# A change to a kernel

A Trainium2 kernel in raw Bass. Each change is traced through the code before it is run; then its result is given, and at the end why.

## The inputs

From the reference program:

~~~python
D_MODEL = 1024
BATCH = 1
SEQ = 1024
DEPTH = 1
DEC_BATCH = 8
DEC_SEQ = 4
PAST_LEN = 4096
PAGE_SIZE = 128
HEAD_DIM = 64
ATT_HEADS = 8
ATT_KV_HEADS = 2
ATT_REP = ATT_HEADS // ATT_KV_HEADS
CMP_BLOCK = 32
CMP_STRIDE = 16
CMP_HIDDEN = 64
SEL_BLOCK = 64
SEL_TOPN = 16
WINDOW = 512
SEL_Q_BLOCK = 64
WIN_Q_BLOCK = 128
N_BUCKETS = 32
MAX_DISTANCE = 128
SSD_HEADS = 8
SSD_HEAD_DIM = 64
SSD_GROUPS = 2
SSD_REP = SSD_HEADS // SSD_GROUPS
SSD_STATE = 64
SSD_CONV = 4
SSD_CHUNK = 128
D_ATT = ATT_HEADS * HEAD_DIM
D_SSD = SSD_HEADS * SSD_HEAD_DIM
D_MIX = D_ATT + D_SSD
D_KV = ATT_KV_HEADS * HEAD_DIM
D_CONV = D_SSD + 2 * SSD_GROUPS * SSD_STATE
D_FF = ((8 * D_MODEL // 3 + 255) // 256) * 256
OFF_KV = D_ATT
OFF_GATE = OFF_KV + 6 * D_KV
OFF_Z = OFF_GATE + 3 * ATT_HEADS
OFF_XBC = OFF_Z + D_SSD
OFF_DT = OFF_XBC + D_CONV
D_IN = OFF_DT + SSD_HEADS
RMS_EPS = 1e-6
SEL_FORCE = 1e30
kernel_name = 'hymba_nsa_ssd_step'
~~~

The reference program's inputs, by name, type and shape:

~~~text
x_prompt: float32 [1, 1024, 1024]
x_sample: float32 [8, 4, 1024]
cache_k_cmp: float32 [1, 320, 128, 2, 64]
cache_v_cmp: float32 [1, 320, 128, 2, 64]
cache_k_sel: float32 [1, 320, 128, 2, 64]
cache_v_sel: float32 [1, 320, 128, 2, 64]
cache_k_win: float32 [1, 8, 512, 2, 64]
cache_v_win: float32 [1, 8, 512, 2, 64]
state_conv: float32 [1, 8, 3, 768]
state_ssm: float32 [1, 8, 8, 64, 64]
page_table: int32 [8, 32]
norm_mix: float32 [1, 1024]
w_in: float32 [1, 1024, 2592]
q_norm: float32 [1, 64]
k_norm: float32 [1, 64]
cmp_pe: float32 [1, 2, 32, 64]
cmp_w1: float32 [1, 2, 32, 64, 64]
cmp_w2: float32 [1, 2, 64, 64]
rel_bias: float32 [32, 8]
conv_w: float32 [1, 4, 768]
conv_b: float32 [1, 768]
dt_bias: float32 [1, 8]
a_log: float32 [1, 8]
d_skip: float32 [1, 8]
ssd_norm: float32 [1, 512]
w_out: float32 [1, 1024, 1024]
norm_ffn: float32 [1, 1024]
w_gate: float32 [1, 1024, 2816]
w_up: float32 [1, 1024, 2816]
w_down: float32 [1, 2816, 1024]
~~~

## The kernel

This version passes the check below. Parts that the changes do not touch are left out, as marked.

~~~python
import math
from collections import deque, namedtuple
from contextlib import ExitStack, contextmanager
import numpy as np
import concourse.bass as bass
from concourse import mybir
from concourse.alu_op_type import AluOpType as ALU
ACT = mybir.ActivationFunctionType
AX = mybir.AxisListType
F32 = mybir.dt.float32
U32 = mybir.dt.uint32
I32 = mybir.dt.int32
P = 128
DM, SEQ, DB, DS, PAST, PAGE = 1024, 1024, 8, 4, 4096, 128
HD, NH, NG, REP = 64, 8, 2, 4
CSTRIDE, CHID, SELB, TOPN, WIN = 16, 64, 64, 15, 512
NBUCK, MAXDIST = 32, 128
DKV = NG * HD
# ... lines 19 to 27 left out
NT = SEQ // P
# ... lines 29 to 38 left out
def _shape_constants():
# ... lines 40 to 42 left out
    parts = {
# ... lines 44 to 60 left out
    at, out = 0, []
# ... lines 62 to 90 left out
def stage(nc, names):
    with ExitStack() as ctx:
        found = {}
        nums = []
        for name in names.split():
            count = 1
            if "*" in name:
                name, count = name.split("*")
            sems = [ctx.enter_context(nc.semaphore(f"{name}_{i}")) for i in range(int(count))]
            nums += [x.num for x in sems]
            found[name] = sems[0] if count == 1 else sems
        yield named(**found)
        with nc.Block() as block:
            @block.sync
            def _(sp):
                nums.sort()
                first = 0
                for i in range(1, len(nums) + 1):
                    if i == len(nums) or nums[i] != nums[i - 1] + 1:
                        sp.sem_clear(range(nums[first], nums[i - 1] + 1))
                        first = i
class Chain:
    def __init__(self, engine, sem):
        self.engine, self.sem, self.n = engine, sem, 0
# ... lines 115 to 126 left out
CONV, ROWS, ZGATE, NORM, SMALL = "conv", "rows", "z", "norm", "small"
# ... lines 128 to 142 left out
        at = (g * REP + 2 * rp) * BCOPIES * BIASW + 127 - p0
        sp.dma_start(m.table[p0:p0 + BCOPIES, k % 2, :, SEQ - 256:SEQ],
                     bass.AP(m.negbias_dram.tensor, at, [[BIASW - 1, BCOPIES], [BCOPIES * BIASW, 2], [1, 256]])).then_inc(sem, 16)
def stage_project(nc, io, m):
# ... lines 147 to 154 left out
    by_act = [kind[b] == CONV for b, p in items]
# ... lines 156 to 204 left out
    N_CMP = SEQ // CSTRIDE
# ... lines 206 to 237 left out
    FIRST_WIN = (SEQ - WIN) // P
# ... lines 239 to 242 left out
    with stage(nc, "x_loaded*3 raw_landed*3 first_landed*3 w_first w_hi w_ready x_root x_scaled x_turned u_whole u_hi u_ready projected taken_a "
# ... lines 244 to 255 left out
        def taken(engine, i):
            engine.wait_ge(s.taken_a if by_act[i] else s.taken_v, taken_before[i])
# ... lines 258 to 267 left out
        def load_parameters(sp):
            for dst, src, sem in (
# ... lines 270 to 277 left out
                sp.dma_start(dst, src, allow_slow_non_contiguous=True).then_inc(sem, 16)
        N_PARAMS = 11
        with nc.Block() as block:
            @block.sync
            def _(sp):
# ... lines 283 to 296 left out
                def store_back(b, i):
# ... lines 298 to 310 left out
                    if which in (4, 5):
# ... lines 312 to 314 left out
                        dst = out_tiles(prompt_out[which])[:, lo - FIRST_WIN:hi - FIRST_WIN, :]
                    else:
                        dst = out_tiles(prompt_out[which])[:, lo:hi, :]
                    sp.dma_start(dst, src[:, lo:hi, :] if which in (3, 5) else stage_rows[:, 0:hi - lo, :]).then_inc(sem, 16)
                def window_caches():
                    flat = lambda o: o.rearrange("o b t g d -> (o b) t (g d)")
                    for dst, old in ((io.s_k_win, io.cache_k_win), (io.s_v_win, io.cache_v_win)):
                        sp.dma_start(flat(dst)[:, 0:WIN - DS, :], flat(old)[:, DS:WIN, :]).then_inc(s.kept, 16)
# ... lines 323 to 380 left out
                for dst, new in ((io.s_k_win, io.kw_new), (io.s_v_win, io.vw_new)):
                    sp.dma_start(flat(dst)[:, WIN - DS:WIN, :], new.rearrange("(b t) c -> b t c", b=DB)).then_inc(s.kept, 16)
# ... lines 383 to 386 left out
            def _(pe):
# ... lines 388 to 411 left out
                def head_sums(i):
# ... lines 413 to 416 left out
                    else:
                        pe.wait_ge(s.taken_cmp, 2)
# ... lines 419 to 440 left out
                def compress(kv):
# ... lines 442 to 445 left out
                    else:
                        pe.wait_ge(s.taken_cmp, 1)
# ... lines 448 to 463 left out
                def turn_kc():
                    pe.wait_ge(s.kc_normed, 1)
                    nc.tensor.transpose(SIDE[:, 0:N_CMP], kc[:, :], c("ident")[0:N_CMP, 0:N_CMP]).then_inc(s.kc_turned, 1)
# ... lines 467 to 527 left out
            def _(act):
# ... lines 529 to 535 left out
                def u_hi(j):
                    for h in range(2):
                        act.wait_ge(s.u_whole, 2 * j + h + 1)
                        nc.scalar.activation(u[:, HI, 4 * h:4 * h + 4, j * P:j * P + rows[j]],
                                             ut_of(j)[:, 4 * h:4 * h + 4, 0:rows[j]], ACT.Copy).then_inc(s.u_hi, 1)
                def w_hi(b, half):
                    q = 2 * b + half
                    before = 0 if q < RAW_RING else RAW_RING + q % RAW_RING
                    act.wait_ge(landed(q), 16 * sum(len(blocks[y // 2][2]) for y in range(before if before else q, q + 1, RAW_RING)))
# ... lines 545 to 547 left out
                    nc.scalar.activation(wp[:, b % W_RING, HI, 4 * half:4 * half + 4, 0:width],
                                         raw_of(q)[:, :, 0:width], ACT.Copy).then_inc(s.w_hi, 1)
                def take_conv(i):
# ... lines 551 to 556 left out
                    if p < 2:
                        nc.scalar.activation(ev[:, slot_of[b], lo:lo + PIECE], bank[:, 0:PIECE], ACT.Copy).then_inc(s.taken_a, 1)
                        return
                    nc.scalar.activation(ev[:, slot_of[b], lo:lo + PROMPT_END], bank[:, 0:PROMPT_END], ACT.Copy)
                    nc.scalar.activation(raws[:, b, :, 3:3 + DS], bank[:, PROMPT_END:PIECE].rearrange(
                        "p (b t) -> p b t", b=DB), ACT.Copy).then_inc(s.taken_a, 1)
# ... lines 563 to 595 left out
                def keys_hi(b):
# ... lines 597 to 601 left out
                    nc.scalar.activation(m.kd[64:P, br, 1, :], src[64:P, :], ACT.Copy, scale=-1.0).then_inc(s.keys_hi, 1)
                    nc.scalar.activation(m.kd[0:64, br, 1, :], src[64:P, :], ACT.Copy, scale=-1.0).then_inc(s.keys_split, 1)
# ... lines 604 to 609 left out
                def copy_back(b, i):
# ... lines 611 to 628 left out
                    else:
                        q = n_stage[b, i]
                        if q >= 2:
                            act.wait_ge(s.stored[q % 2], 16 * sum(1 for y in range(q % 2, q - 1, 2) if not
# ... lines 633 to 636 left out
                for dst, src in ((gain_rows[0:KT, :], io.norm_mix.rearrange("o (c p) -> (o c) p", p=P)),
                                 *[(gain_rows[KT + i:KT + i + 1, h * HD:(h + 1) * HD], g) for i, g in
                                   enumerate((io.q_norm, io.k_norm)) for h in range(2)]):
                    act.dma_start(dst, src).then_inc(s.gains_in, 16)
# ... lines 641 to 661 left out
                for i, (b, p) in enumerate(items):
# ... lines 663 to 673 left out
                    if b == FIRST_NORM and p == 0:
                        nc.scalar.activation(st[:, 2:4], st[:, 0:2], ACT.Sqrt, scale=1.0 / HD,
                                             bias=c("eps")[0:N_CMP, :]).then_inc(s.kc_root, 1)
# ... lines 677 to 697 left out
            def _(pool):
                def w_lo(b):
                    width = sum(y[1] for y in blocks[b][2])
# ... lines 701 to 706 left out
                        nc.gpsimd.tensor_tensor(low, raw_of(q)[:, :, 0:width],
                                                wp[:, b % W_RING, HI, 4 * half:4 * half + 4, 0:width].bitcast(F32),
                                                ALU.subtract).then_inc(s.w_ready, 1)
                def keep_tail(b):
                    pool.wait_ge(s.tapped, b + 1)
                    nc.gpsimd.tensor_copy(tail[:, b, 24:27], ev[:, slot_of[b], 3 + SEQ - 3:3 + SEQ])
# ... lines 713 to 718 stand in the diff
                y.then_inc(s.padded, 1)
                for b in range(1, W_RING):
                    w_lo(b)
                for b in range(W_RING, len(blocks)):
                    if b - W_RING < 6:
                        keep_tail(b - W_RING)
                    w_lo(b)
            @block.vector
            def _(dve):
                chain = Chain(dve, s.dve_c)
# ... lines 729 to 754 left out
                def taps(b):
                    dve.wait_ge(s.tapped, b + 1)
                    slot = ev[:, slot_of[b], :]
                    small = m.xc[:, b, SEQ:TOK].rearrange("p (b t) -> p b t", b=DB)
                    for k in range(1, 4):
                        y = nc.vector.scalar_tensor_tensor(m.xc[:, b, 0:SEQ], slot[:, k:k + SEQ], m.convw[:, k, b:b + 1],
                                                           m.xc[:, b, 0:SEQ], ALU.mult, ALU.add)
# ... lines 762 to 784 left out
                def put_pe(kv):
                    b = CMP_BLOCKS[kv]
                    dve.wait_ge(s.turned_back, n_back[b, 2] + 1)
                    nc.vector.tensor_copy(ev[:, slot_of[b], 3 + SEQ:3 + TOK], pe_T[:, kv, :]).then_inc(s.pe_put, 1)
                def add_halves(kv):
# ... lines 790 to 792 left out
                    for rows_ in (slice(0, CHID), slice(CHID, P)):
                        nc.vector.tensor_tensor(m.cmp_pre[rows_, kv:kv + 1], SUMS[0:CHID, kv * P + N_CMP:kv * P + N_CMP + 1],
                                                up[:, kv, 0, N_CMP + 1:N_CMP + 2], ALU.add)
                    for g in range(NG):
                        y = nc.vector.tensor_tensor(up[:, kv, g, 0:N_CMP - 1], up[:, kv, g, 1:N_CMP],
                                                    (SUMS, SIDE)[g][0:CHID, kv * P:kv * P + N_CMP - 1], ALU.add)
                    y.then_inc(s.added, 1)
                def take_compressed(kv):
# ... lines 801 to 807 stand in the diff
                    nc.vector.tensor_reduce(st[:, 0:2], sqc[:, :].rearrange("p (g d) -> p g d", g=NG), AX.X,
                                            ALU.add).then_inc(s.taken_cmp, 1)
                def norm_kc():
                    dve.wait_ge(s.kc_root, 1)
                    dve.wait_ge(m.params_in, 16 * N_PARAMS)
                    chain(nc.vector.reciprocal(st[:, 2:4], st[:, 2:4]))
                    k3 = kc[:, :].rearrange("p (g d) -> p g d", g=NG)
                    chain(nc.vector.tensor_tensor(k3, k3, st[:, 2:4].unsqueeze(2).broadcast_to([N_CMP, NG, HD]), ALU.mult))
                    nc.vector.tensor_tensor(k3, k3, m.kn[0:N_CMP, :].unsqueeze(1).broadcast_to([N_CMP, NG, HD]),
                                            ALU.mult).then_inc(s.kc_normed, 1)
                def take_kc():
                    dve.wait_ge(s.kc_turned, 1)
                    minus = lambda dst, src: nc.vector.tensor_scalar(dst, src, -1.0, None, ALU.mult)
                    minus(m.kcd[0:64, 0, :], SIDE[0:64, 0:N_CMP])
                    minus(m.kcd[0:64, 1, :], SIDE[64:P, 0:N_CMP])
                    minus(m.kcd[64:P, 0, :], SIDE[0:64, 0:N_CMP])
                    chain(minus(m.kcd[64:P, 1, :], SIDE[64:P, 0:N_CMP]))
                    minus(low_kc[64:P, 0, :], SIDE[0:64, 0:N_CMP])
                    chain(minus(low_kc[64:P, 1, :], SIDE[64:P, 0:N_CMP]))
                    nc.vector.tensor_tensor(m.kcd[64:P, :, :], low_kc[64:P, :, :], m.kcd[64:P, :, :].bitcast(F32), ALU.subtract)
                def keys_lo(b):
                    br, src = blocks[b][1] // 2 - 1, ev[:, slot_of[b], 3:3 + SEQ]
# ... lines 830 to 855 left out
                def normed(i):
# ... lines 857 to 881 left out
                    if p == 2:
                        dve.wait_ge(s.taken_v, taken_before[i])
                        dst = m.ksTs if which == 2 else m.kwTs
                        nc.vector.tensor_copy(dst[:, :], ev[:, slot_of[b], 3 + SEQ:3 + TOK]).then_inc(s.keys_done, 1)
# ... lines 886 to 953 left out
    sb = Region(nc, m.work_end, m.mix_start)
# ... lines 955 to 959 left out
def stage_ssd(nc, io, m):
    c = m.c
    sb = Region(nc, m.qT_start, m.work_end - (RING - EARLY) * HW_ * 4)
# ... lines 963 to 1004 left out
    with stage(nc, "cmp_loaded padded zeroed db_ready sums_ready sums_taken ex_ready s0_turned s0_taken cm_ready cpad_ready diag_ready bm_ready "
# ... lines 1006 to 1008 left out
        with nc.Block() as block:
# ... lines 1010 to 1122 left out
            def _(act):
# ... lines 1124 to 1139 left out
                def take_out(b):
                    act.wait_ge(s.turned_out, b + 1)
                    nc.scalar.activation(hout[:, b, :, :, :].rearrange("p i g n -> p (i g n)"), m.bank[TURN][:, 0:256],
                                         ACT.Copy).then_inc(s.out_taken, 1)
# ... lines 1144 to 1147 left out
                act.wait_ge(s.zeroed, 1)
# ... lines 1149 to 1159 left out
            def _(pool):
# ... lines 1161 to 1167 left out
                def to_end(i):
# ... lines 1169 to 1172 left out
                    dst = xes[:, :] if i == 0 else xe[:, i % 2, :]
# ... lines 1174 to 1183 left out
                nc.gpsimd.memset(states[:, 0, :], 0.0).then_inc(s.zeroed, 1)
# ... lines 1185 to 1196 left out
            def _(dve):
                chain = Chain(dve, s.dve_c)
                def prologue():
# ... lines 1200 to 1217 left out
                    dve.wait_ge(s.zeroed, 1)
# ... lines 1219 to 1309 left out
                    sp.dma_start(hd(io.p_ssm)[:, 0, i, :], hout[:, DB, i % 2, i // 2, :]).then_inc(m.ssd_stored, 16)
                sp.wait_ge(s.cmp_loaded, 16 * 4)
W_OUT_EARLY, SPLIT_BY_POOL = KT // 2, (1, 3)
SUBS = PAGE // CSTRIDE
CW = CSTRIDE * DKV
def stage_prompt_attention(nc, io, m):
# ... lines 1316 to 1325 stand in the diff
    negmax = sb("neg_max", [P, U, 2, 3])
    sums = sb("row_sums", [P, U, 2, 3])
# ... lines 1328 to 1334 stand in the diff
    def pt_slot(F):
# ... lines 1336 to 1353 stand in the diff
        n = len(fills(u))
        return range(n * i // 4, n * (i + 1) // 4)
    def halves(n):
        return [(a, min(a + 512, n)) for a in range(0, n, 512)]
    def cmp_at(n):
        return 1024 * (n % 2) + 704
    weighed_at, turned_at, pending = {}, {}, deque()
    for u in range(U + BEHIND):
        for i in range(4):
            for f in share(u - BEHIND, i) if u >= BEHIND else ():
                pending.append((u - BEHIND, f))
            weighed_at[u, i] = []
            if len(pending) >= LAG + TOGETHER_P or (u, i) == (U + BEHIND - 1, 3):
                while len(pending) > (LAG if (u, i) != (U + BEHIND - 1, 3) else 0):
                    weighed_at[u, i].append(pending.popleft())
    ends_at = {step: [v for v, f in weighed_at[step] if f == len(fills(v)) - 1] for step in weighed_at}
    burst_end = {v: first_fill[weighed_at[step][-1][0]] + weighed_at[step][-1][1] + 1 for step in ends_at for v in ends_at[step]}
# ... lines 1371 to 1377 stand in the diff
            @block.sync
            def _(sp):
                def gates_by_row():
                    sp.wait_ge(s.gates_out, 16)
                    for b in range(DB):
                        for g in range(NG):
                            src = bass.AP(io.gate_dram.tensor, b * DS * 3 * NH + g * 3 * REP, [[3 * NH, DS], [3, REP], [1, 3]])
                            p0 = (b % B4) * 32 + g * 16
                            sp.dma_start(m.gate_rows[p0:p0 + 16, b // B4, :], src).then_inc(s.gates_in, 16)
                def sample_bias_tables(p0):
                    for q in range(DS):
                        sp.dma_start(m.srow[p0 + q * REP:p0 + (q + 1) * REP, :],
                                     bass.AP(m.bias_dram.tensor, (p0 // 16) % NG * REP * BCOPIES * BIASW + 127 - q,
                                             [[BCOPIES * BIASW, REP], [1, 132]])).then_inc(s.tables, 16)
                sp.dma_start(io.gate_dram, m.gates[0:NS, NT, :]).then_inc(s.gates_out, 16)
                for u in range(Q_RAW, U):
                    sp.wait_ge(s.q_split, u - Q_RAW + 1)
                    for half in range(2):
                        double_queries(sp, m, u, half).then_inc(s.q_loaded[u % Q_RAW], 16)
                    for k in range(2, len(HEAD_PAIRS)):
                        if u == 8 * (k - 1) + 5:
                            sp.wait_ge(s.prepared, 32 * (k - 1))
                            load_table(sp, m, k, s.table_in[k - 2])
# ... lines 1401 to 1408 left out
                sp.wait_ge(s.tables, 16 * 32)
                sp.wait_ge(s.gates_in, 16 * DB * NG)
            @block.tensor
            def _(pe):
                def scores(u, i):
                    t, g, rp = units[u]
                    n, branch = 4 * u + i, i // 2
                    pe.wait_ge(s.q_split, u + 1)
                    if n >= 2:
                        pe.wait_ge(s.prepared, n - 1)
                    keys = keys_of(t, branch)
                    lo = (t + 1) * P - keys
                    parts = [(m.bank[2 * (n % 2) + h][:, 0:b - a], m.kd[:, branch, g, lo + a:lo + b])
                             for h, (a, b) in enumerate(halves(keys))]
                    if branch == 1:
                        at = cmp_at(n)
                        parts.append((m.psum[:, at:at + cmp_keys(t) + 1], m.kcd[:, g, 0:cmp_keys(t) + 1]))
                    for out, k in parts:
                        for part in (HI, LO):
                            mm = nc.tensor.matmul(out, qs[:, u % Q_UNITS, part, i % 2, :], k, start=part == HI, stop=part == LO)
                    mm.then_inc(s.scored, 1)
                def turn(v, f):
                    t, g, rp = units[v]
                    F = first_fill[v] + f
                    if F >= 3:
                        copied(pe, F - 3)
                    for k, (br, _, col, width) in enumerate(fills(v)[f]):
                        pe.wait_ge(s.scaled, 2 * v + (1 if br == SEL else 2))
                        src = psel if br == SEL else pwc
                        for r in range(2):
                            x = nc.tensor.transpose(m.bank[4 + F % 3][0:width, (2 * k + r) * P:(2 * k + r + 1) * P],
                                                    src[:, v % RING_P, r, col:col + width], c("ident"))
                    x.then_inc(s.turned, 1)
                def weigh(v, f):
                    t, g, rp = units[v]
                    F = first_fill[v] + f
                    copied(pe, F)
                    at = v % O_SLOTS * P
                    for k, (br, kt, col, width) in enumerate(fills(v)[f]):
                        x = (m.vc[0:width, g * HD:(g + 1) * HD] if br == CMP else
                             m.v[:, kt, 0 if br == SEL else 1, g * HD:(g + 1) * HD])
                        for r in range(2):
                            mm = nc.tensor.matmul(m.bank[7][64 * r:64 * r + 64, at:at + P], x, pt_slot(F)[0:width, k, r, :],
                                                  start=(br == SEL and kt == 0), stop=(br == CMP))
                    mm.then_inc(s.weighted, 1)
                ended = 0
                for u in range(U + BEHIND):
                    for i in range(4):
                        if u < U:
                            scores(u, i)
                        if u >= BEHIND:
                            for f in share(u - BEHIND, i):
                                turn(u - BEHIND, f)
                        if weighed_at[u, i] and ended:
                            pe.wait_ge(s.o_taken, ended)
                        for v, f in weighed_at[u, i]:
                            weigh(v, f)
                        ended += len(ends_at[u, i])
            def copy(engine, v, f):
                F = first_fill[v] + f
# ... lines 1469 to 1482 stand in the diff
            @block.scalar
            def _(act):
                def exps(u, i):
                    t, g, rp = units[u]
                    n, branch, r = 4 * u + i, i // 2, i % 2
                    act.wait_ge(s.prepared, n + 1)
                    br, ring = (SEL, psel) if branch == 0 else (WINB, pwc)
                    p = ring[:, u % RING_P, r, 0:keys_of(t, branch)]
                    x = nc.scalar.activation(p, p, ACT.Exp, scale=-1.0, bias=negmax[:, u, r, br:br + 1],
                                             accum_out=sums[:, u, r, br:br + 1])
                    if branch == 1:
                        p = pwc[:, u % RING_P, r, CC:CC + cmp_keys(t)]
                        x = nc.scalar.activation(p, p, ACT.Exp, scale=-1.0, bias=negmax[:, u, r, CMP:CMP + 1],
                                                 accum_out=sums[:, u, r, CMP:CMP + 1])
                    x.then_inc(s.exp_done, 1)
                for u in range(U + BEHIND):
                    for i in range(4):
                        if u >= BEHIND:
                            for f in share(u - BEHIND, i):
                                if by_act[first_fill[u - BEHIND] + f]:
                                    copy(act, u - BEHIND, f)
# ... lines 1504 to 1506 left out
            def _(pool):
                chain = Chain(pool, s.pool_c)
                def split_queries(u):
                    if u >= Q_RAW:
                        pool.wait_ge(s.q_loaded[u % Q_RAW], 32 * (u // Q_RAW))
                    else:
                        pool.wait_ge(m.q_first, 16 * 4)
                    if u >= Q_UNITS:
                        pool.wait_ge(s.scored, 4 * (u - Q_UNITS + 1))
                    raw, part = qd[:, u % Q_RAW, :, :], qs[:, u % Q_UNITS, :, :, :]
                    chain(nc.gpsimd.tensor_copy(part[:, HI, :, :], raw))
                    nc.gpsimd.tensor_tensor(part[:, LO, :, :], raw, part[:, HI, :, :].bitcast(F32),
# ... lines 1519 to 1524 stand in the diff
                    if u + 3 < U:
                        split_queries(u + 3)
                    t, g, rp = units[u]
                    gate = lambda r, br: m.gates[:, t, 3 * head(u, r) + br:3 * head(u, r) + br + 1]
                    pool.wait_ge(s.rated, 2 * u + 1)
                    for r in range(2):
                        p = psel[:, u % RING_P, r, 0:(t + 1) * P]
# ... lines 1532 to 1537 stand in the diff
                    x.then_inc(s.scaled, 1)
            @block.vector
            def _(dve):
                chain = Chain(dve, s.dve_c)
                def prepare(u, i):
                    t, g, rp = units[u]
                    n, branch, r = 4 * u + i, i // 2, i % 2
                    k = HEAD_PAIRS.index((g, rp))
                    table = m.table[:, k % 2, r, :]
                    keys = keys_of(t, branch)
                    br, ring = (SEL, psel) if branch == 0 else (WINB, pwc)
                    start, at = 1024 * (n % 2), cmp_at(n)
# ... lines 1550 to 1555 stand in the diff
                            dve.wait_ge(s.table_in[k - 2], 16 * (P // BCOPIES))
                    dve.wait_ge(s.scored, n + 1)
                    if branch == 1:
                        if t >= 4:
                            old = m.psum[:, start:start + P]
                            nc.vector.tensor_tensor(old, old, c("far"), ALU.subtract)
                        chain(nc.vector.tensor_tensor_reduce(
                            pwc[:, u % RING_P, r, CC:CC + cmp_keys(t)], m.psum[:, at:at + cmp_keys(t)],
                            table[:, 927 - P * t:SEQ:16], 1.0, 3e38, ALU.add, ALU.min,
                            negmax[:, u, r, CMP:CMP + 1]))
                        nc.vector.tensor_scalar(negmax[:, u, r, CMP:CMP + 1], negmax[:, u, r, CMP:CMP + 1], 1e29, None,
                                                ALU.min)
                    mx = nc.vector.tensor_tensor_reduce(ring[:, u % RING_P, r, 0:keys], m.psum[:, start:start + keys],
                                                        table[:, SEQ - keys:SEQ], 1.0, 3e38, ALU.add, ALU.min,
                                                        negmax[:, u, r, br:br + 1])
                    mx.then_inc(s.prepared, 1)
                def rate(u, part):
                    dve.wait_ge(s.exp_done, 4 * u + 2 * part + 2)
                    brs = slice(SEL, SEL + 1) if part == 0 else slice(CMP, WINB + 1, WINB - CMP)
                    sc = scale[:, u, :, brs]
                    chain(nc.vector.tensor_scalar(sc, sums[:, u, :, brs], 1e-30, None, ALU.max))
                    nc.vector.reciprocal(sc, sc).then_inc(s.rated, 1)
                def take_o(v):
                    t, g, rp = units[v]
                    dve.wait_ge(s.weighted, burst_end[v])
                    k = 2 * g + rp
                    at = v % O_SLOTS * P
                    nc.vector.tensor_copy(m.mix[:, t, k * P:(k + 1) * P], m.bank[7][:, at:at + P]).then_inc(s.o_taken, 1)
                ended = []
                for u in range(U + BEHIND):
                    for i in range(4):
                        if u < U:
                            prepare(u, i)
                        if u >= BEHIND:
                            for f in share(u - BEHIND, i):
                                if not by_act[first_fill[u - BEHIND] + f]:
                                    copy(dve, u - BEHIND, f)
# ... lines 1593 to 1604 left out
SLOTS = 8
HW_ = CSTRIDE * DKV // 2
def sample_order():
# ... lines 1608 to 1612 left out
    fills = []
# ... lines 1614 to 1636 left out
def sample_attention(nc, io, m, w):
    c = m.c
    order, chunks = sample_order(), sample_chunks()
    at = {fill: f for f, fill in enumerate(order)}
# ... lines 1641 to 1648 left out
    def by_act(f):
# ... lines 1650 to 1657 left out
    with stage(nc, "zeroed q_placed turned copied_v copied_a used grouped w2_in win_k_in win_v_in shifted added hidden_done projected "
# ... lines 1659 to 1661 left out
        def copied(engine, f):
            engine.wait_ge(s.copied_a if ACT_FILLS[f] else s.copied_v, copies_before[f])
# ... lines 1664 to 1670 left out
        with nc.Block() as block:
            @block.sync
            def _(sp):
# ... lines 1674 to 1684 left out
                def load_w_out():
                    sp.wait_ge(s.turned, at["comp", 15, 7] + 1)
                    for k in range(W_OUT_EARLY):
                        sp.dma_start(m.w_out_raw[:, k, :], io.w_out[0, k * P:(k + 1) * P, :]).then_inc(m.w_out_in[k], 16)
                sp.wait_ge(s.zeroed, 1)
# ... lines 1690 to 1695 left out
                sp.wait_ge(s.turned, at["win", 0, 3] + 1)
# ... lines 1697 to 1704 left out
            def _(pool):
# ... lines 1706 to 1710 left out
                nc.gpsimd.memset(w.q[:, :, :, :], 0.0).then_inc(s.zeroed, 1)
                for n, chunk in list(enumerate(chunks))[EARLY:]:
                    if n >= RING:
# ... lines 1714 to 1716 left out
                        elif kind == "keys":
                            pool.wait_ge(s.turned, at["keys", hb, 4 * h + 2 * sh + 1, chunks[n - RING][4]] + 1)
# ... lines 1719 to 1722 left out
            def _(pe):
                def turn(f):
# ... lines 1725 to 1758 left out
                    x.then_inc(s.turned, 1)
# ... lines 1760 to 1771 left out
                def project(u):
                    if u == 0:
                        pe.wait_ge(s.zeroed, 1)
# ... lines 1775 to 1870 left out
            def copy(engine, f):
                kind, hb, i = order[f][:3]
                engine.wait_ge(s.turned, f + 1)
# ... lines 1874 to 1876 left out
                dst = w.kcT[:, 512 * i:512 * (i + 1)] if kind == "kc" else w.fill[:, f % SLOTS, :]
                parts = [(dst, bank[:, :])]
                if kind == "weights" and i == 9:
                    parts = [(dst[:, 0:256], bank[:, 0:256]), (dst[0:DS, 256:512], bank[0:DS, 256:512])]
# ... lines 1881 to 1885 left out
                x.then_inc(s.copied_a if ACT_FILLS[f] else s.copied_v, 1)
            def weights_turned(engine, i):
                engine.wait_ge(s.turned, at["weights", 0, i] + 1)
            @block.scalar
            def _(act):
                chain = Chain(act, s.act_c)
                def shift(u):
# ... lines 1893 to 1895 left out
                    nc.scalar.activation(w.up[0:CHID, :], m.bank[u % 2][CHID:P, 0:256], ACT.Copy).then_inc(s.shifted, 1)
                    nc.scalar.activation(w.up[CHID:P, :], m.bank[u % 2][0:CHID, 256:512], ACT.Copy).then_inc(s.shifted, 1)
# ... lines 1898 to 1919 left out
                def compressed_exp(hb):
# ... lines 1921 to 1923 left out
                    nc.scalar.activation(w.pc[:, 0:255], m.bank[6][:, 0:255], ACT.Exp, bias=w.nm[:, hb, 0:1],
                                         accum_out=w.sum[:, hb, 0:1]).then_inc(s.c_exp, 1)
                def raw_scores(hb, j):
# ... lines 1927 to 1931 left out
                    nc.scalar.activation(w.ss[:, DS + j * 512:DS + (j + 1) * 512], m.bank[(j + 1) % 2][:, :],
                                         ACT.Copy).then_inc(s.raw_taken, 1)
                def window_exp(hb):
                    act.wait_ge(s.w_ready, hb + 1)
                    nc.scalar.activation(w.sw[:, :], w.sw[:, :], ACT.Exp, bias=w.nm[:, hb, 1:2],
                                         accum_out=w.sum[:, hb, 1:2]).then_inc(s.w_exp, 1)
                def scores_exp(hb, e):
                    act.wait_ge(s.s_ready, hb + 1)
                    part = w.ss[:, (DS + 1024 * e if e else 0):DS + 1024 * (e + 1)]
                    nc.scalar.activation(part, part, ACT.Exp, bias=w.nm[:, hb, 2:3],
                                         accum_out=w.sum[:, hb, 2 + e:3 + e]).then_inc(s.s_exp, 1)
# ... lines 1943 to 1968 left out
            def _(dve):
                chain = Chain(dve, s.dve_c)
                def group(G, h):
# ... lines 1972 to 1974 left out
                    if G >= 2:
                        dve.wait_ge(s.turned, at["comp", (G - 2) // 2, 4 * (G % 2) + 3] + 1)
# ... lines 1977 to 1979 left out
                def place_queries():
                    dve.wait_ge(s.zeroed, 1)
# ... lines 1982 to 1994 left out
                def take(u):
                    dve.wait_ge(s.projected, u + 1)
                    hb, b = u // 8, u % 8 // 2
                    dst = (w.kraw[:, hb, b * 256:(b + 1) * 256] if u % 2 == 0 else
                           w.vc[:, hb, b, :, :].rearrange("p h x -> p (h x)"))
                    nc.vector.tensor_copy(dst, m.bank[2][:, 0:256]).then_inc(s.taken, 1)
# ... lines 2001 to 2027 left out
                def block_scores(hb):
                    dve.wait_ge(s.zeroed, 1)
# ... lines 2030 to 2146 left out
    sb = Region(nc, m.sample_end, m.work_end - RING * HW_ * 4)
# ... lines 2148 to 2150 left out
    w.fill = sb("turned", [P, SLOTS, 512])
# ... lines 2152 to 2160 left out
    w.vc = sb("vc_s", [P, 2, B4, 2, DKV])
# ... lines 2162 to 2173 left out
    w.sum = sb("row_sums_s", [P, 2, 7])
    w.rs = sb("row_scale_s", [P, 2, 3])
    sample_attention(nc, io, m, w)
def stage_finish_mixer(nc, io, m):
# ... lines 2178 to 2200 left out
    with stage(nc, "o_loaded x_loaded*3 w_hi w_split w_split_pool turned mT_hi mT_ready mixed h_ready h_stored h_normed "
                   "h_turned u_whole u_sum u_hi u_split h_root h_rstd act_c h_early") as s:
        with nc.Block() as block:
            @block.sync
            def _(sp):
# ... lines 2206 to 2209 left out
                for j in range(n):
# ... lines 2211 to 2214 left out
                    if j == 0:
# ... lines 2216 to 2218 left out
                        for g in range(NG):
                            rows_of_g = bass.AP(m.os_dram.tensor, g * (16 * P + HD), [[32 * P, DB], [REP * P, DS], [P, REP], [1, HD]])
                            sp.dma_start(m.mix[0:NS, NT, g * REP * HD:(g + 1) * REP * HD], rows_of_g).then_inc(s.o_loaded, 16)
# ... lines 2222 to 2232 left out
            def _(act):
                chain = Chain(act, s.act_c)
                def mix_hi(j, halves=range(2)):
                    for h in halves:
                        if j == NT or h == 1:
                            act.wait_ge(s.turned, j + h if j < NT else j + h + 1)
                        if j >= 2:
                            act.wait_ge(s.mixed, 2 * (j - 1))
                        nc.scalar.activation(mT[:, j % 2, HI, 4 * h:4 * h + 4, 0:rows[j]], mixed_T(j, h),
                                             ACT.Copy).then_inc(s.mT_hi, 1)
# ... lines 2243 to 2248 left out
                for k in range(KT):
# ... lines 2250 to 2253 left out
                    nc.scalar.activation(wo[:, HI, k, :], raw[:, k, :], ACT.Copy, scale=gain).then_inc(s.w_hi, 1)
                for j in range(n + 1):
                    if j + 1 < n:
                        mix_hi(j + 1)
                    if j >= 1:
                        i = j - 1
                        statistics(i)
                        for p in {5: range(7)}.get(i, ()):
                            act.wait_ge(s.u_sum, 5)
                            x_hi = m.u[0, PRODUCTS[p], HI]
                            nc.scalar.activation(x_hi[:, :, :], m.u_whole[0, PRODUCTS[p]][:, :, :], ACT.Copy).then_inc(s.u_hi, 1)
                        for p in {NT - 2: range(len(FIRST))}.get(i, ()):
                            act.wait_ge(m.first_sum, sum(q in W_SUMS for q in FIRST[:p + 1]))
                            nc.scalar.activation(m.first_wp[p][:, HI, :, :], first_weights(m, p), ACT.Copy).then_inc(m.first_hi, 1)
# ... lines 2268 to 2475 left out
def stage_ffn(nc, io, m):
# ... lines 2477 to 2503 left out
    bank = lambda tg, i: m.bank[banks[tg][i]][:, 0:QUARTER]
# ... lines 2505 to 2518 left out
    with stage(nc, "landed*2 w_sum w_hi w_split u_sum u_hi u_split m_done copied c_done silu_done g_ready "
# ... lines 2520 to 2522 left out
        with nc.Block() as block:
# ... lines 2524 to 2572 left out
            def _(act):
                def hi(t, side, p):
# ... lines 2575 to 2587 left out
                    nc.scalar.activation(wp[side, p][:, HI, :, :], src, ACT.Copy).then_inc(s.w_hi, 1)
                def copy(t, side, tg, i):
# ... lines 2590 to 2592 left out
                    nc.scalar.activation((s5 if i == 5 else s2)[:, :], bank(tg, i), ACT.Copy).then_inc(s.copied, 1)
# ... lines 2594 to 2596 left out
                def u_hi(p):
# ... lines 2598 to 2600 left out
                    nc.scalar.activation(m.u[1, i, HI][:, :, :], m.u_whole[1, i][:, :, :], ACT.Copy).then_inc(s.u_hi, 1)
# ... lines 2602 to 2671 left out
            def _(dve):
# ... lines 2673 to 2705 left out
                def one_set(t, side, tg, work):
# ... lines 2707 to 2709 left out
                    scaled = lambda n: dve.wait_ge(s.g_ready, at(t, 8, 4 * tg + 4 + n))
# ... lines 2711 to 2896 left out
def down_w_hi(nc, act, s, d, w):
# ... lines 2898 to 2900 left out
        src = d.w_x[w % W_SLOTS][:, :]
    else:
        down_w_slot(act, s, w)
        src = down_piece(act, s, d, pieces[0], step % PAIRS)
    nc.scalar.activation(d.w_hi[w % W_SLOTS][:, :], src, ACT.Copy).then_inc(s.wd_hi, 1)
def down_g_hi(nc, act, s, d, j):
    act.wait_ge(s.g_in[j % G_SLOTS], 16 * (j // G_SLOTS + 1))
    nc.scalar.activation(d.g_hi[j % G_SLOTS][:, :], d.g_x[j % G_SLOTS][:, :], ACT.Copy).then_inc(s.gd_hi, 1)
def down_scalar(nc, act, s, d):
    def rest_copy(c):
# ... lines 2911 to 2913 left out
        nc.scalar.activation(d.rest_low[0:NS, :], d.bank[D_REST_BANKS[c]][NS:2 * NS, :], ACT.Copy).then_inc(s.rest_low, 1)
    for j in range(2, D_STEPS):
        if j == D_EARLY:
            act.wait_ge(s.m_done, 28 * PAIRS)
        if j == 9:
            act.wait_ge(s.rest_in, 16)
            nc.scalar.activation(d.rest[:, :, 0:NS], d.rest_x[:, :, :], ACT.Copy).then_inc(s.rest_hi, 1)
# ... lines 2921 to 2966 left out
    src = d.w_x[w % W_SLOTS][:, :] if len(pieces) == 3 else down_piece(dve, s, d, pieces[0], step % PAIRS)
# ... lines 2968 to 3024 left out
        self.nc, self.at, self.end = nc, start, end
# ... lines 3026 to 3031 left out
class Memory:
    def __init__(self, nc):
        self.psum = nc.alloc_psum_tensor("banks", [P, 8 * 512], F32)
        self.bank = [self.psum[:, i * 512:(i + 1) * 512] for i in range(8)]
        start, end = -(-nc.sbuf_base // 32) * 32, nc.sbuf_usable_end // 32 * 32
        self.base_start = start
        sb = Region(nc, start, end)
# ... lines 3039 to 3056 left out
        self.qTs = sb("qTs", [P, REP, NS])
        self.ksTs = sb("ksTs", [P, NS])
        self.kwTs = sb("kwTs", [P, NS])
        self.half_rows = sb("half_rows", [P, 2, 2 * DB], U32)
        self.ysum = sb("y_squares", [P, 3, NT + 1, NG])
        self.dt_start = sb.at
# ... lines 3063 to 3069 stand in the diff
        self.z = sb("z", [P, NT + 1, DSSD])
        self.z_end = sb.at
        self.xc = sb("conv_out", [P, 6, TOK])
        self.qT_start = sb.at
        self.qT = sb("qT", [P, REP, SEQ])
        self.kd_start = sb.at
        self.kd = sb("key_parts", [P, 2, NG, SEQ], F32R)
        self.kd_end = sb.at
        self.v_start = sb.at
        self.v = sb("v", [P, NT + 1, 2, DKV])
# ... lines 3080 to 3083 left out
        self.mix = nc.alloc_sbuf_tensor_at("mix", [P, NT + 1, DM], F32, offset=self.mix_start)
        self.ring = nc.alloc_sbuf_tensor_at("cache_ring", [P, RING, HW_], F32, offset=self.work_end - RING * HW_ * 4)
        self.hin = self.mix[:, 0:DB, DATT:DATT + 4 * HD].rearrange("p b (i g d) -> p b i g d", i=2, g=NG)
# ... lines 3087 to 3111 left out
_OUTS = [('y_prompt', (1, SEQ, DM)), ('y_sample', (DB, DS, DM))] + \
    [(f'p_{n}', (1, 1, SEQ, NG, HD)) for n in ('k_cmp', 'v_cmp', 'k_sel', 'v_sel')] + \
# ... lines 3114 to 3139 left out
~~~

## The check

Each version is built for the chip and then run in the instruction-level simulator with its race detector on. The run must end, and the outputs must be finite and agree with the reference within bounds. A version can fail by a data race, a semaphore race, a deadlock, NaN or inf, wrong values, a read of memory that it has not written, or a refusal by the build. The simulator fills memory that was never written with NaN and refuses most reads of bytes that still belong to an earlier tile.

## Change 1, to the kernel above

~~~diff
--- before.py
+++ after.py
@@ -713,6 +713,7 @@
                     nc.gpsimd.tensor_copy(tail[:, b, 0:24].rearrange("p (b t) -> p b t", b=DB),
                                           raws[:, b, :, DS:DS + 3]).then_inc(s.tail_kept, 1)
                 nc.gpsimd.memset(warm[:, :], 1.0).then_inc(s.warmed, 1)
+                nc.gpsimd.memset(m.vc[:, :], 0.0)
                 nc.gpsimd.memset(hid[:, :, :, :], 0.0)
                 for k in range(EV_RING):
                     y = nc.gpsimd.memset(ev[:, k, 0:3], 0.0)
@@ -801,7 +802,7 @@
                     dve.wait_ge(s.projected_cmp, kv + 1)
                     src = SUMS[0:N_CMP, (2 + kv) * P:(3 + kv) * P]
                     if kv == 1:
-                        nc.vector.tensor_copy(m.vc[:, :], src).then_inc(s.taken_cmp, 1)
+                        nc.vector.tensor_copy(m.vc[0:N_CMP, :], src).then_inc(s.taken_cmp, 1)
                         return
                     chain(nc.vector.tensor_copy(kc[:, :], src))
                     chain(nc.vector.tensor_tensor(sqc[:, :], kc[:, :], kc[:, :], ALU.mult))
@@ -1316,10 +1317,10 @@
     c = m.c
     assert SEQ // SELB <= 16
     sb = Region(nc, m.prompt_att_start, m.work_end)
-    BEHIND, RING_P = 2, 3
+    BEHIND, RING_P, CC = 2, 3, 640
     psel = sb("p_sel", [P, RING_P, 2, SEQ])
-    pwc = sb("p_win_cmp", [P, RING_P, 2, 704])
-    SLOTS_P = 8
+    pwc = sb("p_win_cmp", [P, RING_P, 2, CC + P])
+    SLOTS_P = 10
     pt = Region(nc, m.work_end, m.mix_start)("p_T", [P, 4, 2, 2, P])
     qs = sb("q_parts", [P, Q_UNITS, 2, 2, P], F32R)
     U = NT * NG * 2
@@ -1328,7 +1329,6 @@
     scale = sb("row_scale", [P, U, 2, 3])
     qd, units = m.qd, UNITS
     CMP, SEL, WINB = 0, 1, 2
-    CC = 640
     win_tiles = lambda t: min(t, 4) + 1
     cmp_keys = lambda t: 8 * t + 7
     keys_of = lambda t, branch: (t + 1) * P if branch == 0 else win_tiles(t) * P
@@ -1336,18 +1336,20 @@
         x = F % SLOTS_P
         if x < 4:
             return pt[:, x, :, :, :]
+        if x >= 8:
+            return m.mix[:, NT, 512 * (x - 8):512 * (x - 7)].rearrange("p (k r q) -> p k r q", k=2, r=2)
         return m.mix[:, 2 * (x - 4):2 * (x - 4) + 2, 3 * 256:DM].rearrange("p k (r q) -> p k r q", r=2)
     def tiles(u):
         t = units[u][0]
         return ([(SEL, k, k * P, P) for k in range(t + 1)] +
-                [(WINB, t + 1 - win_tiles(t) + k, k * P, P) for k in range(win_tiles(t))] + [(CMP, 0, CC, cmp_keys(t))])
+                [(WINB, t + 1 - win_tiles(t) + k, k * P, P) for k in range(win_tiles(t))] + [(CMP, 0, CC, P)])
     def fills(u):
         x = tiles(u)
         return [x[i:i + 2] for i in range(0, len(x), 2)]
     first_fill = [0]
     for u in range(U):
         first_fill.append(first_fill[-1] + len(fills(u)))
-    LAG, TOGETHER_P, O_SLOTS = 2, 4, 4
+    LAG, TOGETHER_P, O_SLOTS = 2, 6, 4
     by_act = [F % 4 != 3 for F in range(first_fill[-1])]
     copies_before = [sum(1 for x in by_act[:F + 1] if x == by_act[F]) for F in range(first_fill[-1])]
     def share(u, i):
@@ -1371,7 +1373,7 @@
     def head(u, r):
         t, g, rp = units[u]
         return g * REP + 2 * rp + r
-    with stage(nc, "gates_out gates_in tables q_loaded*2 q_split zeroed table_in*2 scored prepared exp_done rated scaled turned copied_v copied_a weighted o_taken dve_c pool_c") as s:
+    with stage(nc, "gates_out gates_in tables q_loaded*2 q_split zeroed cleared table_in*2 scored prepared exp_done rated scaled turned copied_v copied_a weighted o_taken dve_c pool_c") as s:
         def copied(engine, F):
             engine.wait_ge(s.copied_a if by_act[F] else s.copied_v, copies_before[F])
         with nc.Block() as block:
@@ -1469,14 +1471,10 @@
                 engine.wait_ge(s.turned, F + 1)
                 if F >= SLOTS_P:
                     engine.wait_ge(s.weighted, F - SLOTS_P + 1)
-                widths = [x[3] for x in fills(v)[f]]
-                dst, src = pt_slot(F), m.bank[4 + F % 3][:, :].rearrange("p (k r q) -> p k r q", k=2, r=2)
-                whole = sum(1 for x in widths if x == P)
-                parts = [(dst[:, 0:whole, :, :], src[:, 0:whole, :, :])] if whole else []
-                if whole < len(widths):
-                    parts.append((dst[0:widths[-1], whole, :, :], src[0:widths[-1], whole, :, :]))
-                for to, have in parts:
-                    x = nc.scalar.activation(to, have, ACT.Copy) if by_act[F] else nc.vector.tensor_copy(to, have)
+                n = len(fills(v)[f])
+                to = pt_slot(F)[:, 0:n, :, :]
+                have = m.bank[4 + F % 3][:, :].rearrange("p (k r q) -> p k r q", k=2, r=2)[:, 0:n, :, :]
+                x = nc.scalar.activation(to, have, ACT.Copy) if by_act[F] else nc.vector.tensor_copy(to, have)
                 x.then_inc(s.copied_a if by_act[F] else s.copied_v, 1)
             def region(n, keys):
                 return m.psum[:, 1024 * (n % 2):1024 * (n % 2) + keys]
@@ -1519,6 +1517,7 @@
                                             ALU.subtract).then_inc(s.q_split, 1)
                 split_queries(0)
                 nc.gpsimd.memset(m.table[:, :, :, 0:SEQ - 256], 0.0).then_inc(s.zeroed, 1)
+                nc.gpsimd.memset(pwc[:, :, :, CC:CC + P], 0.0).then_inc(s.cleared, 1)
                 for u in range(1, 3):
                     split_queries(u)
                 for u in range(U):
@@ -1532,6 +1531,8 @@
                         x = nc.gpsimd.tensor_scalar(p, p, scale[:, u, r, SEL:SEL + 1], gate(r, SEL), ALU.mult, ALU.mult)
                     x.then_inc(s.scaled, 1)
                     pool.wait_ge(s.rated, 2 * u + 2)
+                    if u >= RING_P and units[u - RING_P][0] > t:
+                        nc.gpsimd.memset(pwc[:, u % RING_P, :, CC + cmp_keys(t):CC + cmp_keys(units[u - RING_P][0])], 0.0)
                     for r in range(2):
                         for br, p in ((WINB, pwc[:, u % RING_P, r, 0:win_tiles(t) * P]), (CMP, pwc[:, u % RING_P, r, CC:CC + cmp_keys(t)])):
                             x = nc.gpsimd.tensor_scalar(p, p, scale[:, u, r, br:br + 1], gate(r, br), ALU.mult, ALU.mult)
@@ -1550,6 +1551,8 @@
                     if i == 0:
                         if u >= RING_P:
                             dve.wait_ge(s.turned, first_fill[u - RING_P + 1])
+                        if u == 0:
+                            dve.wait_ge(s.cleared, 1)
                         if u == 1:
                             dve.wait_ge(s.zeroed, 1)
                         if k >= 2 and u % 8 == 0:
@@ -3063,7 +3066,7 @@
         self.dt = sb("dt", [P, NT + 1, 16])
         self.cmp_pre = sb("cmp_pe_sum", [P, 2])
         self.kcd = sb("kc_parts", [P, NG, SEQ // CSTRIDE], F32R)
-        self.vc = sb("vc", [SEQ // CSTRIDE, DKV])
+        self.vc = sb("vc", [P, DKV])
         self.sample_end = sb.at
         sb("projection_scalars", [P, 40])
         self.z_start = sb.at
~~~

### Trace

1. Hunks in diff order.
 - Project, Pool: adds `memset(m.vc[:, :], 0.0)` before the `hid` memset.
 - Project, DVE: the copy into `m.vc` now names rows 0:64.
 - Prompt attention: `CC` is defined early, `pwc` goes from 704 to 768 columns, and `SLOTS_P` from 8 to 10.
 - `pt_slot`: slots 8 and 9 are the halves of `m.mix[:, NT, :]`.
 - `tiles`: the CMP width becomes 128. `TOGETHER_P` goes from 4 to 6.
 - New semaphore `cleared`.
 - `copy`: one whole copy instead of a split one.
 - Pool: one initial clear of `pwc[..., CC:CC+P]` and a conditional memset per unit.
 - DVE: waits on `cleared` at u = 0.
 - Memory: `vc` becomes [128, 128].

2. Allocation of `vc`. Before and after it takes 128 fp32 = 512 bytes of each partition, so `sample_end` and everything behind it stay put. Rows 64:128 lie in bytes already reserved under that name.

3. Who writes `m.vc`? Pool writes all 128 rows and DVE later writes rows 0:64. Could the memset land after the copy? The memset has no increment, but it is ahead of `hid` and the `ev` pads, and the last pad has `y.then_inc(s.padded, 1)`. The Trainium skill's GPSIMD page says each core runs its share in order and an instruction completes only when all eight cores have finished, so `padded` covers the memset. DVE's copy waits `projected_cmp >= 2`, whose matmuls use `hid`. The waits on `padded` are in left-out lines, but the neighbouring `hid` memset needs the same ordering. Nothing printed shows scratch over `vc` early in the project stage; the tensor placements there are left out.

4. Size of `pwc`: 3 * 2 * 768 * 4 = 18432 bytes, was 16896, a growth of 1536 bytes. `prompt_att_start` and `Q_UNITS` are not printed, so the total cannot be formed.

5. Transposes with width 128. `src[:, v % RING_P, r, 640:768]` reads columns up to 767, inside the 768. For t = 0 the softmax writes only 7 columns, 640:647. Are 647:767 written? Pool's initial memset covers `pwc[:, :, :, CC:CC + P]` for all three slots and both r. DVE at u = 0 waits `cleared >= 1` before its first write, so the clear cannot wipe u = 0. Units 1 and 2 follow on DVE's queue. Pool reaches the clear after `split_queries(0)` and the `m.table` memset, neither of which needs DVE at u = 0, so no cycle arises.

6. Are the tail columns exactly zero for every unit? `vc` rows 8t+7 to 62 hold real values, so a stale probability there would count.
 - If the slot's former unit has a smaller or equal t, the columns from `cmp_keys(t)` on are still zero.
 - If it had t = 7 and the new t = 2, the memset clears 640+23 to 640+63, and 703 on was never written by probabilities.
 - By induction per slot (u, u-3, u-6) the tail is zero in any unit order.
 - Window data ends at column 5 * 128 = 640 and does not enter it.

7. Ordering of the conditional memset. It follows `rated >= 2u + 2`. `rate(u)` is behind `prepare(u, 0)` on DVE, which waits `turned >= first_fill[u - 2]`, so all transposes of unit u-3 are complete. The next reader is `turn(u)`, which waits `scaled >= 2u + 2` for CMP; that increment is on a Pool instruction behind the memset. The first `scaled` increment of the unit concerns `psel` only, and WINB also waits for the second. ScalarE's exponentials for u are finished before `rated`. This closes.

8. `copy`. For n = 2 it reads banks 4 to 6, all 512 columns and 128 partitions, and `turn` now writes 128 rows for each k and r. For an odd tile count (t = 0: 3 tiles, 2 fills) the last fill has n = 1 and reads columns 0:256, exactly those written. No unwritten PSUM is read. `weigh` then contracts over 128 rows: rows 64:128 of `m.vc` are zeros and the matching weights are zeros, so the products are finite. Row 63 comes from the same projection as before.

9. Slots 8 and 9. `512 * (x - 8)` gives 0:512 and 512:1024 of tile 8, rearranged to 2 * 2 * 128 = 512, so the shapes fit. Does anything live there? `m.hin` covers tiles 0:8, columns 512:768, which is why slots 4 to 7 use 768:1024. `take_o` writes tiles t <= 7, columns 0:512. Attention rows of tile 8 arrive in the finish stage, from `os_dram`. The SSD results for the samples could be in columns 512:1024. The SSD region starts at `qT_start` and would cover `kd` and `v`, which the prompt attention reads, so SSD runs afterwards. Other views on `mix` are left out.

10. Slots against the burst length. Fills per unit for t = 0..7 are 2, 3, 4, 5, 6, 6, 7, 7, so `share` yields at most 2 per step. Pending is at most 7 before a step and 9 inside it. `copy` of F waits `weighted >= F - 9`, that is, fill F-10. With at most 9 pending (F-8 to F), F-10 was weighed in an earlier burst. `turn(F)` waits for the copy of F-3, which needs F-13. No wait refers to the burst that it blocks.

11. Output slots. A burst weighs 6 or 7 fills. At the smallest units it can touch one fill of a neighbour, then 2 and 3, then another neighbour: four units, in four slots of `O_SLOTS = 4`, assuming eight different t per head pair as the `u % 8` lines suggest. The slot of the fourth was used by the unit before the first, ended earlier, and PE waits `o_taken >= ended`. The final flush of up to 9 fills spans at most four units too. Each unit's `start` clears bits in bank 7, but the preceding unit has then finished accumulating. `burst_end` is computed from the same table, so `take_o` waits for the whole burst and bank 7 has no reader beside PE's writes.

12. `cleared` is incremented once, waited on once, and is in the stage's list, so it is cleared with the others after the block. Pool memsets target SBUF only, which is legal.

13. Weighing. The riskiest accesses are the new slots in `m.mix[:, NT, :]`, supported by the SSD region's overlap with `kd` and `v`, and the wider CMP transpose, closed by the initial clear with `dve.wait_ge(s.cleared, 1)` and the conditional memset. What remains is unseen placement and space. The forecast is that the version passes.

Verdict before the run: it passes the check (chance of passing: 80 in 100).

### Result

The version passed the check. It also gave the right result on a Trainium2 chip.

## Why change 1 passed

A near version failed with a data race:

~~~text
RaceCondition: Serialization hazard (Pool instruction with Q7 core 4 writing SBUF partitions 64-79 then Pool instruction with Q7 core 0 writing SBUF partitions 64-79): the earlier instruction is Pool instruction #5 and engine Pool is only synchronized with Pool instructions through #4 when the current instruction issues; two Q7 cores both reading, or both writing, the same 16 SBUF partitions at the same time can corrupt data and hang the Pool engine (seen on trn2 hardware). Make the Pool engine wait for the earlier instruction's completion before it issues the current one.
Earlier instruction:
[cut]
~~~

From that version to this one:

~~~diff
--- before.py
+++ after.py
@@ -714,5 +714,5 @@
                                           raws[:, b, :, DS:DS + 3]).then_inc(s.tail_kept, 1)
                 nc.gpsimd.memset(warm[:, :], 1.0).then_inc(s.warmed, 1)
-                nc.gpsimd.memset(m.vc[N_CMP:P, :], 0.0)
+                nc.gpsimd.memset(m.vc[:, :], 0.0)
                 nc.gpsimd.memset(hid[:, :, :, :], 0.0)
                 for k in range(EV_RING):
~~~

The fragile place is the added `nc.gpsimd.memset(m.vc[:, :], 0.0)`. The enlarged `vc` needs zeros only in rows 64 to 127, because DVE fills `m.vc[0:N_CMP, :]`. The near version cleared just those rows with `m.vc[N_CMP:P, :]`.

The rule comes from the message together with the settled core map: Q7 cores are counted from the operand's start partition. In that memset core 0 therefore writes partitions 64-79. The earlier Pool instruction #5, starting at partition 0, has core 4 on those partitions. Pool was synchronized only through #4, so two cores could write the same 16 partitions together, although the buffers differ. The message numbers only the earlier instruction. The pair is likely the `warm` memset or a close predecessor, then the `vc` memset.

With `m.vc[:, :]` the clear starts at partition 0, so core 4 keeps 64-79 here and no wait is needed. The clear now also covers rows DVE writes. It is queued before the pads whose last one carries `y.then_inc(s.padded, 1)`, and DVE copies after `projected_cmp` reaches 2. The waits on `padded` are not printed.

The widened CMP tiles stay finite and exact through the initial `pwc` clear with `dve.wait_ge(s.cleared, 1)` and the conditional memset.

The trace in hindsight. Steps 5 to 8 closed the values: zero tails, full copies and zero `vc` rows. The decisive Pool hazard was never examined. Step 3 followed the memset towards DVE and `padded` but not its unsynchronized Pool neighbours or its start partition, and step 12 closed the Pool memsets with "target SBUF only, which is legal". Step 13 ranked the mix slots and CMP transposes as riskiest, and the near run does not bear on either.

Recounted: fills 2, 3, 4, 5, 6, 6, 7, 7; at most 9 pending; slot reuse at F-10.

Steps 3, 4, 9 and 11 rested on left-out lines: waits on `padded`, region sizes, stage order with other `mix` views, and unit order. The pass shows that space sufficed and that the simulator found no conflict there.

To carry over. When a Pool instruction is added among unsynchronized Pool instructions, compare start partitions: a clear starting at 64 gives core 0 the partitions that core 4 holds in a neighbour starting at 0, even when the buffers differ.
